# A change to a kernel

A Trainium2 kernel in raw Bass. Each change is traced through the code before it is run; then its result is given, and at the end why.

## The inputs

From the reference program:

~~~python
D_MODEL = 1024
BATCH = 1
SEQ = 128
DEPTH = 2
DEC_BATCH = 1
DEC_SEQ = 512
PAST_LEN = 256
GRID_W = 64
HEAD_DIM = 64
MIX_WIDTH = D_MODEL
GROUP_WIDTH = MIX_WIDTH // 4
GROUP_HEADS = GROUP_WIDTH // HEAD_DIM
GLA_HEADS = GROUP_HEADS
GLA_LOWRANK = 16
GLA_TAU = 16.0
GLA_CHUNK = 64
SWA_HEADS = GROUP_HEADS
SWA_KV_HEADS = 2
SWA_WINDOW = 128
SWA_BLOCK = 128
NA_HEADS = GROUP_HEADS
NA_KH = 8
NA_KW = 16
GDN_HEADS = GROUP_HEADS
GDN_CONV = 3
GDN_CHUNK = 64
D_FF = 2816
N_EXPERTS = 8
TOP_K = 2
D_FF_EXPERT = 1024
N_DENSE = (DEPTH + 1) // 2
N_MOE = DEPTH // 2
ROPE_BASE = 10000.0
CTX_BLOCK = 128
EPS = 1e-6
NEG_INF = -1e30
SWA_KV_WIDTH = SWA_KV_HEADS * HEAD_DIM
IN_SPLITS = [GROUP_WIDTH] * 4 + [GLA_LOWRANK] * 2 + [GROUP_WIDTH, SWA_KV_WIDTH, SWA_KV_WIDTH] + [GROUP_WIDTH] * 3 + [GROUP_WIDTH] * 4 + [GDN_HEADS] * 4
IN_COLS = sum(IN_SPLITS)
kernel_name = 'hybrid_parallel_heads_diffusion_step'
~~~

The reference program's inputs, by name, type and shape:

~~~text
x_prompt: float32 [1, 128, 1024]
x_sample: float32 [1, 512, 1024]
cache_swa_k: float32 [1, 2, 2, 256, 64]
cache_swa_v: float32 [1, 2, 2, 256, 64]
cache_na_k: float32 [1, 2, 4, 256, 64]
cache_na_v: float32 [1, 2, 4, 256, 64]
state_gla: float32 [1, 2, 2, 4, 64, 64]
state_gdn: float32 [1, 2, 2, 4, 64, 64]
c: float32 [1, 1024]
c_ctx: float32 [1024]
w_mod: float32 [2, 1024, 6144]
b_mod: float32 [2, 6144]
norm1_g: float32 [2, 1024]
norm2_g: float32 [2, 1024]
w_in: float32 [2, 1024, 3376]
w_out: float32 [2, 1024, 1024]
gla_wup: float32 [2, 2, 16, 256]
gla_bup: float32 [2, 2, 256]
gla_onorm: float32 [2, 64]
swa_qnorm: float32 [2, 64]
swa_knorm: float32 [2, 64]
swa_sink: float32 [2, 4]
na_qnorm: float32 [2, 64]
na_knorm: float32 [2, 64]
na_rpb: float32 [2, 4, 15, 31]
gdn_conv: float32 [2, 3, 768]
gdn_alog: float32 [2, 2, 4]
gdn_dtbias: float32 [2, 2, 4]
gdn_onorm: float32 [2, 64]
ffn_w1: float32 [1, 1024, 2816]
ffn_w3: float32 [1, 1024, 2816]
ffn_w2: float32 [1, 2816, 1024]
moe_router: float32 [1, 1024, 8]
moe_w1: float32 [1, 8, 1024, 1024]
moe_w3: float32 [1, 8, 1024, 1024]
moe_w2: float32 [1, 8, 1024, 1024]
~~~

## The kernel

This version passes the check below. Parts that the changes do not touch are left out, as marked.

~~~python
from contextlib import ExitStack
import numpy as np
import concourse.bass as bass
from concourse import mybir
F32 = mybir.dt.float32
BF16 = mybir.dt.bfloat16
F16 = mybir.dt.float16
ALU = mybir.AluOpType
ACT = mybir.ActivationFunctionType
AX = mybir.AxisListType
P = 128
D = 1024
KT = D // P
NP_TOK, NS_TOK = 128, 512
T = NP_TOK + NS_TOK
# ... lines 16 to 18 left out
L = 64
PAST = 256
# ... lines 21 to 23 left out
NE = 8
WCOL = 256
SLOT = KT * WCOL
NSLOT = 4
W_SCALE = 512.0
N_MOD, N_IN, N_OUT = 6 * D // WCOL, 12, D // WCOL
DENSE_ITEMS = FF // WCOL
EXPERT_ITEMS = 4
CAP = 128
# ... lines 33 to 36 left out
V_COLS = 384
AQ, AK, AV, SMALL, AR, SQ, SK, NQ, NK, DQ, DK, DV, DR = 0, 2, 4, 6, 7, 9, 11, 12, 14, 16, 18, 20, 22
NBLK = 24
R_BETA, R_DEC = 32, (64, 96)
C_N1, C_N2, C_BMOD, C_BUP, C_AON, C_SQN, C_SKN, C_SINK, C_NQN, C_NKN, C_CONV, C_ALOG, C_DTB, C_DON, C_EPS, C_ONE, \
    C_ZERO = 0, 8, 16, 64, 68, 69, 70, 71, 75, 76, 77, 95, 96, 97, 98, 99, 100
NPAR = 101
OA, OB, OC, OD = 0, 2, 4, 6
def build(nc, A):
    with ExitStack() as ctx:
        def sb(name, shape, dt=F32):
            return ctx.enter_context(nc.sbuf_tensor(name, shape, dt))
        def sem(name):
            return ctx.enter_context(nc.semaphore(name))
        xT = sb("xT", [P, KT, T])
        hT = sb("hT", [P, KT, T])
        pj = sb("pj", [P, NBLK, T])
        vtok = sb("vtok", [P, 5, V_COLS])
# ... lines 55 to 57 left out
        ident = sb("ident", [P, P])
# ... lines 59 to 65 left out
        swamask = sb("swamask", [P, 3 * P])
        nmask = sb("nmask", [P, 2, L])
        ck = sb("ck", [P, 3, PAST])
        cv = sb("cv", [P, 2, V_COLS])
        st_a = [sb(f"st_a{s}", [P, 2, 2, L]) for s in range(2)]
        st_d = [sb(f"st_d{s}", [P, 2, 2, L]) for s in range(2)]
        par = sb("par", [P, DEPTH, NPAR])
# ... lines 73 to 76 left out
        cols = sb("cols", [P, 32])
        att = sb("att", [P, 16])
        rt = sb("rt", [P, KT, NE])
        tri = sb("tri", [P, NE, NE], BF16)
        before = sb("before", [P, P], BF16)
        tokid = sb("tokid", [P, 5], F16)
        block_expert = sb("block_expert", [P, BLOCKS], mybir.dt.int32)
        ps = ctx.enter_context(nc.psum_tensor("ps", [P, 8 * 512], F32))
        cossin = hT[:, 6:8, 0:NS_TOK]
        cE = hT[:, :, 0:2]
        wk = work[:, :, :].rearrange("p a b -> p (a b)")
        scr = scan[:, :, :].rearrange("p a b -> p (a b)")
        rpb = pj[:, 0:8, :].rearrange("p a b -> p (a b)")[:, 0:4 * 16 * L].rearrange(
            "p (h m c) -> p h m c", h=4, m=16)
        def tmp(n):
            return wk[:, n * T:(n + 1) * T]
        def pair(n):
            return ps[:, (n % 4) * 1024:(n % 4) * 1024 + T]
        def bank(n, w=512):
            return ps[:, n * 512:n * 512 + w]
        def halves(region, n):
            return region.bitcast(F16)[:, 0:n], region.bitcast(F16)[:, n:2 * n]
        def split_slot(phase, n):
            at = (wk[:, 0:SLOT], wk[:, SLOT:2 * SLOT], scr[:, 0:SLOT], scr[:, SLOT:2 * SLOT])
            return halves(at[n % (4 if phase == "ffn" else 2)], SLOT)
        def split_h(phase):
            region = pj[:, 16:24, :].rearrange("p a b -> p (a b)") if phase == "ffn" else scr
# ... lines 104 to 108 left out
            nc.tensor.matmul(out, w[0], x[1], start=False, stop=False)
            return nc.tensor.matmul(out, w[1], x[0], start=False, stop=stop)
        def slot3(n):
            return ring[:, n % NSLOT, :].rearrange("p (k c) -> p k c", k=KT)
        def slot2(n):
            return ring[:, n % NSLOT, :].rearrange("p (c n) -> p c n", c=2)
        c_loaded = sem("c_loaded")
        consts_loaded = sem("consts_loaded")
        w_loaded = [sem(f"w_loaded{i}") for i in range(NSLOT)]
        w_used = sem("w_used")
        w_loaded += [sem(f"w_loaded{i}") for i in range(NSLOT, NRING)]
        x_loaded = [sem(f"x_loaded{i}") for i in range(2)]
        y_back = [sem(f"y_back{i}") for i in range(5)]
        meeting = sem("meeting")
        names = """front_sq front_sum front_r decay_ready decay_read decay_in decay_ln blocks_ready ht_ready
            m_high m_used m_done s_ready e_ready t_ready hd_high hd_low xt_ready xg_high xg_low
            y_free y_stored oh_ready tab_mm tab_ready xk_mm xk_free diag_ready rt_logits rt_shift rt_exp rt_chosen
# ... lines 126 to 133 stand in the diff
        block = ctx.enter_context(nc.Block())
        met = {"pe": 0, "dve": 0, "act": 0}
        def meet(who, eng):
            met[who] += 1
            eng.drain().then_inc(meeting, 1)
            eng.wait_ge(meeting, 3 * met[who])
        base_mod = [0, 0]
        base_in, base_out, base_ffn = [0, 0], [0, 0], [0, 0]
        n = 0
        for l in range(DEPTH):
            base_mod[l] = n
            n += N_MOD
            base_in[l] = n
            n += N_IN + 2
            base_out[l] = n
            n += N_OUT
# ... lines 150 to 157 left out
        M_AT = {x: n for n, x in enumerate(MSEQ)}
# ... lines 159 to 161 left out
        hrows = nc.dram_tensor("hrows", (T, D), F32, kind="Internal").ap()
        yslots = nc.dram_tensor("yslots", (BLOCKS * CAP, D), F32, kind="Internal").ap()
# ... lines 164 to 197 left out
        def split_act(act, phase):
            hi, lo = split_h(phase)
            for a in range(0, KT, 4):
                nc.scalar.copy(hi[:, a:a + 4, :], hT[:, a:a + 4, :]).then_inc(S["h_high"], 1)
        def split_dve(dve, phase):
            hi, lo = split_h(phase)
            for a in range(0, KT, 4):
                n_h["dve"] += 1
                dve.wait_ge(S["h_high"], n_h["dve"])
                nc.vector.tensor_tensor(lo[:, a:a + 4, :], hT[:, a:a + 4, :], hi[:, a:a + 4, :], ALU.subtract)
# ... lines 208 to 212 left out
        def sigmoid(act, l, out, x, scale=1.0):
            zero, one = par[:, l, C_ZERO:C_ZERO + 1], par[:, l, C_ONE:C_ONE + 1]
            nc.scalar.activation(out, x, ACT.Exp, bias=zero, scale=-scale)
            act.drain()
            nc.scalar.activation(out, out, ACT.Ln, bias=one, scale=1.0)
            act.drain()
            return nc.scalar.activation(out, out, ACT.Exp, bias=zero, scale=-1.0)
        MROW = 2 * N_MOD
        PAD = MROW - 2
        padded = wk[:, 0:KT * (MROW + PAD)].rearrange("p (k c) -> p k c", k=KT)
        mrows = wk[0:MROW, 1024:1024 + WCOL]
        def mod_pe(pe, l):
            pe.wait_ge(S["c_padded"], l + 1)
            for j in range(N_MOD):
                pe.wait_ge(w_loaded[(base_mod[l] + j) % NSLOT], 16 * uses(base_mod[l] + j))
                w = slot3(base_mod[l] + j)
                for k in range(KT):
                    mm = nc.tensor.matmul(ps[0:MROW, 0:WCOL], padded[:, k, PAD - 2 * j:PAD - 2 * j + MROW], w[:, k, :],
# ... lines 231 to 267 left out
        def norm_dve(dve, call, early):
# ... lines 269 to 275 left out
            for k in range(0, KT + 2, 2):
                if k < KT:
                    nc.vector.tensor_tensor(hT[:, k:k + 2, :], xT[:, k:k + 2, :],
                                            rstd.unsqueeze(1).to_broadcast([P, 2, T]), ALU.mult).then_inc(S["normed_v"], 1)
# ... lines 280 to 294 left out
        def norm_act(act, call, l, early):
# ... lines 296 to 301 left out
            nc.scalar.activation(rstd, rstd, ACT.Exp, bias=par[:, l, C_ZERO:C_ZERO + 1],
                                 scale=-0.5).then_inc(S["rstd_ready"], 1)
            for k in range(1, KT, 2):
                act.wait_ge(S["normed_v"], call * (KT // 2) + k // 2 + 1)
                for s, (a, b) in enumerate(STREAMS):
                    nc.scalar.activation(hT[:, k, a:b], hT[:, k, a:b], ACT.Identity,
                                         bias=mod[:, 24 * w + k, s:s + 1], scale=s1[:, w, k, s:s + 1])
# ... lines 309 to 327 left out
        def product_pe(pe, l, j):
# ... lines 329 to 339 left out
            else:
                h, t = divmod(j - NBLK, 5)
                n, at, c1 = base_in[l] + N_IN + h, slice(t * P, t * P + P), (WCOL, V_COLS - WCOL)[h]
# ... lines 343 to 372 left out
        def decay_act(act, l):
# ... lines 374 to 376 left out
            nc.scalar.activation(gla_buf, gla_buf, ACT.Ln, bias=par[:, l, C_ONE:C_ONE + 1],
                                 scale=1.0).then_inc(S["decay_ln"], 1)
# ... lines 379 to 388 left out
        def decay_last_act(act, l):
            act.wait_ge(S["decay_scanned"], l + 1)
            for d in range(2):
                nc.scalar.activation(gla_dl[:, 2 * d:2 * d + 2], decay[d][:, :, (L - 1 if d == 0 else 0)::L], ACT.Exp,
                                     bias=par[:, l, C_ZERO:C_ZERO + 1], scale=1.0 / 16)
# ... lines 394 to 439 left out
        def gla_exp_act(act, l, it):
# ... lines 441 to 443 left out
            for d in range(2):
                c = decay[d][:, :, gla_step(it, d)[2]]
                nc.scalar.activation(w4(A_E1)[:, d], c, ACT.Exp, bias=zero, scale=1.0 / 16)
                ins = nc.scalar.activation(w4(A_KI)[:, d], c, ACT.Exp, bias=zero, scale=-1.0 / 16)
            ins.then_inc(S["gla_exp"], 1)
        def gla_front_dve(dve, l, it):
# ... lines 450 to 452 left out
            for d in range(2):
                at = gla_step(it, d)[2]
# ... lines 455 to 459 left out
            for d in range(2):
                a = gla_step(it, d)[1]
                ins = nc.vector.tensor_tensor(w4(A_KE)[:, d], w4(A_KI)[:, d],
                                              gla_dl[:, 2 * d:2 * d + 2, a:a + 1].to_broadcast([P, 2, L]), ALU.mult)
            ins.then_inc(S["gla_front"], 1)
        def gla_front_pe(pe, l, it):
# ... lines 466 to 472 left out
            for d in range(2):
                at = gla_step(it, d)[2]
# ... lines 475 to 482 left out
        def gla_mask_dve(dve, l, it):
            dve.wait_ge(S["gla_pf"], 10 * l + it + 1)
            ins = nc.vector.tensor_tensor(w4(A_AM), bank(4)[:, 0:256].rearrange("p (d g c) -> p d g c", d=2, g=2),
                                          incl[:], ALU.mult)
            ins.then_inc(S["gla_masked"], 1)
        def gla_copy_act(act, l, it):
# ... lines 489 to 491 left out
            nc.scalar.copy(gla_buf[:, 256 * 6:256 * 8], bank(5)).then_inc(S["gla_copied"], 1)
# ... lines 493 to 508 left out
        def gla_state_dve(dve, l, it):
            dve.wait_ge(S["gla_pm"], 10 * l + it + 1)
            dve.drain()
            for d in range(2):
                s, a, at = gla_step(it, d)
# ... lines 514 to 518 left out
                ins = nc.vector.tensor_tensor(o, o, gla_oc(d)[:, 0], ALU.add)
            ins.then_inc(S["gla_state"], 1)
        HALVES = (slice(0, 64), slice(64, 128))
# ... lines 522 to 526 left out
        def s_sum_pe(pe, l, i):
# ... lines 528 to 532 left out
            nc.tensor.matmul(bank(7)[:, 0:b - a], blk[:, :], vt[:, a:b], start=True, stop=True).then_inc(S["front_sum"], 1)
        def s_ln_act(act, l, i):
            act.wait_ge(S["front_sum"], 6 * l + i + 1)
            a, b = PIECE4[i]
            nc.scalar.activation(vt[:, a:b], bank(7)[:, 0:b - a], ACT.Ln, bias=par[:, l, C_EPS:C_EPS + 1],
                                 scale=1.0 / L).then_inc(S["front_ln"], 1)
            if i == 3:
                act.drain()
                nc.scalar.activation(vt, vt, ACT.Exp, bias=par[:, l, C_ZERO:C_ZERO + 1], scale=-0.5).then_inc(S["front_r"], 1)
        def s_apply_dve(dve, l):
# ... lines 543 to 547 left out
            dve.drain().then_inc(S["rope_ready"], 1)
        def rope_pe(pe, l, b):
            pe.wait_ge(S["rope_ready"], l + 1)
            if b:
                pe.wait_ge(S["rope_free"], 3 * l + b)
            nc.tensor.matmul(bank(7), rot[:, :], pj[:, SQ + b, NP_TOK:T], start=True, stop=True).then_inc(S["rope_out"], 1)
        def rope_dve(dve, l, b):
            dve.wait_ge(S["rope_out"], 3 * l + b + 1)
# ... lines 556 to 559 left out
            nc.vector.tensor_tensor(x, x, bank(7), ALU.add).then_inc(S["rope_free"], 1)
# ... lines 561 to 576 left out
        def n_ln_act(act, l, i):
# ... lines 578 to 581 left out
            ins.then_inc(S["front_ln"], 1)
            if i == 1:
# ... lines 584 to 586 left out
                nc.scalar.activation(tail, tail, ACT.Exp, bias=zero, scale=-0.5).then_inc(S["front_r"], 1)
# ... lines 588 to 598 left out
        def conv_dve(dve, l, q):
# ... lines 600 to 612 left out
            dve.drain().then_inc(S["conv_ready"], 1)
        def conv_exp_act(act, l, q):
            act.wait_ge(S["conv_ready"], 3 * l + q + 1)
            if q == 2:
                act.wait_ge(S["conv_sq"], 2 * l + 1)
            sigmoid(act, l, CONV_E[q], pj[:, 2 * q:2 * q + 2, :]).then_inc(S["conv_exp"], 1)
        def conv_silu_dve(dve, l, q):
            dve.wait_ge(S["conv_exp"], 3 * l + q + 1)
# ... lines 621 to 635 left out
        def conv_norm_act(act, l, q):
# ... lines 637 to 641 left out
            nc.scalar.activation(r, r, ACT.Exp, bias=par[:, l, C_ZERO:C_ZERO + 1], scale=-0.5).then_inc(S["conv_r"], 1)
# ... lines 643 to 668 left out
        def spread_act(act, l, n):
            act.wait_ge(S["spread_ready"], 2 * l + n + 1)
            for j in range(1, 4, 2):
                nc.scalar.copy(scan[:, 4 - 4 * n + j, :], pair(j)).then_inc(S["spread_free_a"], 1)
# ... lines 673 to 772 left out
        def scan_out_dve(dve, l):
# ... lines 774 to 789 left out
            dve.wait_ge(S["gate_exp"], l + 1)
# ... lines 791 to 802 left out
        def scan_out_act(act, l):
            meet("act", act)
            sigmoid(act, l, pj[:, DQ:DQ + 2, :], pj[:, AR:AR + 2, :])
            sigmoid(act, l, pj[:, DK:DK + 2, :], pj[:, DR:DR + 2, :]).then_inc(S["gate_exp"], 1)
# ... lines 807 to 811 left out
            nc.scalar.activation(r, r, ACT.Exp, bias=par[:, l, C_ZERO:C_ZERO + 1], scale=-0.5).then_inc(S["hn_r"], 1)
# ... lines 813 to 821 left out
        def interleave(early, late):
            n, at = 0, {}
# ... lines 824 to 831 left out
        PE_AT = interleave([(x,) for x in EARLY], [(x,) for x in LATE])
        DVE_AT, ACT_AT = interleave(DVE_EARLY, DVE_LATE), interleave(ACT_EARLY, ACT_LATE)
        def gdn_wait(eng, kind, l, w, name):
            at = {"gdn_mm": PE_AT, "gdn_el": DVE_AT, "gdn_cp": ACT_AT}[kind]
            eng.wait_ge(S[kind], l * len(at) + at[w, name])
# ... lines 837 to 876 left out
        def cols_pe(pe, l):
            for a in range(10):
                at = slice(a * L, a * L + L)
# ... lines 880 to 902 left out
        def cols_act(act, l):
            act.wait_ge(S["gdn_cols_in"], l + 1)
            nc.scalar.activation(pj[:, SMALL, 416:536], pj[:, SMALL, 256:376], ACT.Exp,
                                 bias=par[:, l, C_ZERO:C_ZERO + 1]).then_inc(S["gdn_cols_ex"], 1)
# ... lines 907 to 909 left out
        def gdn_pe(pe, l, w, x):
            K, Q, V = ((lambda h, g, at, r=r: pj[h, r + g, at]) for r in (DK, DQ, DV))
            if x == "P":
                if w >= 2:
                    gdn_wait(pe, "gdn_el", l, w - 2, "s1")
                for d, g, m, u, h in gunits():
                    at, c = gchunk(w, d, m), slice(L * u, L * u + L)
# ... lines 917 to 945 left out
            elif x == "NQ":
                gdn_wait(pe, "gdn_cp", l, w, "wk")
# ... lines 948 to 971 left out
        def gdn_act(act, l, w, i, late):
            zero = par[:, l, C_ZERO:C_ZERO + 1]
            x = (LATE if late else EARLY)[i]
            if x == "P":
# ... lines 976 to 985 left out
                nc.scalar.activation(gbuf(w, G_E), gbuf(w, G_E), ACT.Exp, bias=zero, scale=-1.0).then_inc(S["gdn_cp"], 1)
            elif x[0] == "U" and x != "U0":
                gdn_wait(act, "gdn_mm", l, w, x)
                nc.scalar.copy(gbuf(w, G_US), gbank(w, 0)).then_inc(S["gdn_cp"], 1)
            elif x == "W":
                gdn_wait(act, "gdn_mm", l, w, "W")
                nc.scalar.copy(gbuf(w, G_W, 1024), ps[:, (4 * (w % 2) + 2) * 512:(4 * (w % 2) + 4) * 512]).then_inc(S["gdn_cp"], 1)
            elif x == "NQ":
                gdn_wait(act, "gdn_mm", l, w, "NQ")
# ... lines 995 to 1000 left out
        def gdn_dve(dve, l, w, i, late):
            tt = nc.vector.tensor_tensor
            x = (LATE if late else EARLY)[i]
            ident8 = eye.unsqueeze(1).to_broadcast([P, 8, L])
# ... lines 1005 to 1018 left out
            elif x == "U0":
                gdn_wait(dve, "gdn_mm", l, w, "U0")
                tt(g8(G_X), ident8, gbank(w, 0).rearrange("p (u c) -> p u c", u=8), ALU.subtract).then_inc(S["gdn_el"], 1)
            elif x[0] == "U":
# ... lines 1023 to 1025 left out
                if v < 5:
                    ins = level(w, v + 1)
                if v == 1:
                    tt(gbuf(w, G_QK).rearrange("p (d u c) -> p d u c", d=2, u=4),
                       gbank(w, 1).rearrange("p (d u c) -> p d u c", d=2, u=4),
                       incl[:, :, 0, :].unsqueeze(2).to_broadcast([P, 2, 4, L]), ALU.mult)
                    dve.drain()
                    tt(gbuf(w, G_QK), gbuf(w, G_QK), gbuf(w, G_E), ALU.mult).then_inc(S["gdn_el"], 1)
                elif v == 2:
                    kb = gbuf(w, G_KB, 1024).rearrange("p (d g n k c) -> p d k g n c", d=2, g=2, n=2, k=2)
                    for d in range(2):
                        tt(kb[:, d, 0], gdir4(gbank(w, 3), d), gcols(c_beta, w, d), ALU.mult)
                        ins = tt(kb[:, d, 1], gdir4(gbank(w, 2), d), gcols(c_egb, w, d), ALU.mult)
                    ins.then_inc(S["gdn_el"], 1)
                elif v == 3:
                    for d in range(2):
                        ins = tt(gdir4(gbuf(w, G_KE), d), gdir4(gbank(w, 2), d), gcols(c_kec, w, d), ALU.mult)
                    ins.then_inc(S["gdn_el"], 1)
                elif v == 4:
                    ins.then_inc(S["gdn_el"], 1)
                else:
                    for d in range(2):
                        ins = tt(gdir(gbuf(w, G_QD), d), gdir(gbuf(w, G_QD), d), pj[:, DQ:DQ + 2, gtok(w, d)], ALU.mult)
                    ins.then_inc(S["gdn_el"], 1)
            elif x[0] == "X":
                v = int(x[1])
                gdn_wait(dve, "gdn_mm", l, w, x)
                for d in range(2):
                    half = slice(256 * d, 256 * d + 256)
# ... lines 1055 to 1058 left out
                    ins = tt(y, y, blocks_of(gbank(w, 1)[:, 256 + 128 * d:384 + 128 * d], v), ALU.subtract)
                ins.then_inc(S["gdn_el"], 1)
            elif x == "NQ":
                gdn_wait(dve, "gdn_mm", l, w, "NQ")
                tt(gbuf(w, G_QD), gbuf(w, G_QD), gbank(w, 1), ALU.subtract).then_inc(S["gdn_el"], 1)
            elif x[0] == "C":
# ... lines 1065 to 1068 left out
                for d in range(2):
                    m = n if d == 0 else 1 - n
                    for g in range(2):
                        st, c = st_d[s][:, d, g], L * (2 * d + g)
                        nc.vector.scalar_tensor_tensor(st, st, gcol(c_gl, w, d, g, m), gbank(w, 2)[:, c:c + L],
                                                       ALU.mult, ALU.add)
                    o = hT[:, OD:OD + 2, gchunk(w, d, m)]
                    ins = tt(o, o, gbank(w, 3)[:, 2 * L * d:2 * L * d + 2 * L].rearrange("p (g c) -> p g c", g=2), ALU.add)
                ins.then_inc(S["gdn_el"], 1)
# ... lines 1078 to 1080 left out
                    if w > 0:
                        gdn_pe(pe, l, w - 1, LATE[i])
                    if w < NW:
                        gdn_pe(pe, l, w, EARLY[i])
        def gdn_all_act(act, l):
            for w in range(NW + 1):
                for i in range(8):
                    if w > 0:
                        gdn_act(act, l, w - 1, i, True)
                    if w < NW:
                        gdn_act(act, l, w, i, False)
        def gdn_all_dve(dve, l):
            cols_end_dve(dve, l)
            dve.drain()
            for w in range(NW + 1):
                for i in range(8):
                    if w > 0:
# ... lines 1098 to 1236 stand in the diff
            hp = split_h("mix")
            for d in range(KT):
                n = base_out[l] + d // 2
                pe.wait_ge(w_used, n + 1)
                if d >= 4:
                    pe.wait_ge(S["out_free"], l * KT + d - 3)
                w = w3k(split_slot("mix", n))
                m = slice(d % 2 * P, d % 2 * P + P)
                for a, b in PIECES:
                    for k in range(KT):
                        mm = mm3(pair(d)[:, a:b], [x[:, k, m] for x in w], [x[:, k, a:b] for x in hp],
                                 k == 0, k == KT - 1)
                mm.then_inc(S["out_ready"], 1)
            meet("pe", pe)
        def out_act(act, l):
            for i in range(N_OUT):
                if i >= 2:
                    act.wait_ge(S["out_ready"], l * KT + 2 * (i - 1))
                split_hi(act, "mix", base_out[l] + i)
            meet("act", act)
        def residual(d, src, g):
            for s, (a, b) in enumerate(STREAMS):
                ins = nc.vector.scalar_tensor_tensor(xT[:, d, a:b], src[:, a:b], mod[:, g + d, s:s + 1],
                                                     xT[:, d, a:b], ALU.mult, ALU.add)
            return ins
        def out_dve(dve, l):
            split_lo(dve, "mix", base_out[l])
            split_lo(dve, "mix", base_out[l] + 1)
            for d in range(KT):
                dve.wait_ge(S["out_ready"], l * KT + d + 1)
                residual(d, pair(d), 16).then_inc(S["out_free"], 1)
# ... lines 1268 to 1271 left out
        vt = vtok[:, :, :].rearrange("p a b -> p (a b)")
        hf = hT[:, :, :].rearrange("p a b -> p (a b)")
        lg3 = wk[:, 0:5 * NE].rearrange("p (t e) -> p t e", t=5)
        ge3 = wk[:, 64:64 + 5 * NE].rearrange("p (t e) -> p t e", t=5)
        chosen = wk[:, 128:128 + 5 * NE]
        cmp = wk[:, 256:256 + 5 * 64].rearrange("p (t e f) -> p t e f", t=5, e=NE)
        ceq = wk[:, 640:640 + 5 * 64].rearrange("p (t e f) -> p t e f", t=5, e=NE)
        nth = [wk[:, 1024 + 64 * c:1024 + 64 * c + 5 * NE] for c in range(2)]
        at_e = wk[:, 1152:1152 + 5 * NE]
        picked = [wk[:, 1216 + 64 * c:1216 + 64 * c + 5 * NE] for c in range(4)]
        before32 = wk[:, 1664:1664 + P]
# ... lines 1283 to 1299 left out
        def msplit(n):
            at = (wk[:, 0:SLOT], wk[:, SLOT:2 * SLOT], scr[:, 0:SLOT], scr[:, SLOT:2 * SLOT], flat[:, 0:SLOT],
                  flat[:, 12288:12288 + SLOT])
            return halves(at[n % NRING], SLOT)
        def xin(b):
            return (scr, wk)[b % 2][:, 2 * SLOT:2 * SLOT + D]
# ... lines 1306 to 1312 left out
        def router_pe(pe):
            for t in range(5):
                for k in range(KT):
                    mm = nc.tensor.matmul(ps[:, t * NE:(t + 1) * NE], hT[:, k, t * P:(t + 1) * P], rt[:, k, :],
                                          start=(k == 0), stop=(k == KT - 1))
            mm.then_inc(S["rt_logits"], 1)
            for g in range(10):
                if g == 7:
                    pe.wait_ge(S["rt_chosen"], 1)
                    for t in range(6):
                        for u in range(min(t + 1, 5)):
                            mm = nc.tensor.matmul(ps[:, t * NE:(t + 1) * NE], before32 if u == t else ones[:, :],
# ... lines 1325 to 1329 left out
                for j in range(4):
                    k = 4 * (g % 2) + j
                    mm = nc.tensor.transpose(bank(1 + g % 7)[:, j * P:(j + 1) * P], hT[:, k, t * P:(t + 1) * P], ident[:, :])
                mm.then_inc(S["ht_ready"], 1)
        def router_act(act):
            def copy(g):
                act.wait_ge(S["ht_ready"], g + 1)
                nc.scalar.copy(htok[:, g // 2, 512 * (g % 2):512 * (g % 2) + 512], bank(1 + g % 7)).then_inc(S["hrow_copied"], 1)
# ... lines 1338 to 1340 left out
            nc.scalar.activation(wk[:, 64:64 + 5 * NE], wk[:, 0:5 * NE], ACT.Exp,
                                 bias=par[:, 1, C_ZERO:C_ZERO + 1]).then_inc(S["rt_exp"], 1)
            for g in range(3, 10):
                copy(g)
        def router_dve(dve):
# ... lines 1346 to 1359 left out
            tt(lg3, lg3, att[:, 0:5].unsqueeze(2).to_broadcast([P, 5, NE]), ALU.subtract).then_inc(S["rt_shift"], 1)
# ... lines 1361 to 1370 left out
            blocks, base, end, t0 = (small[:, 32 + NE * j:40 + NE * j] for j in range(4))
# ... lines 1372 to 1424 left out
        def onehot_dve(dve, b):
            if b >= 1:
                dve.wait_ge(S["tab_mm"], b)
            for j in range(10):
                ins = nc.vector.tensor_scalar(onehot[:, j, :], count_up, float(CAP * b), slot_f[:, j:j + 1], ALU.add, ALU.is_equal)
            ins.then_inc(S["oh_ready"], 1)
# ... lines 1431 to 1437 left out
        def tab_dve(dve, b):
            dve.wait_ge(S["tab_mm"], b + 1)
            nc.vector.tensor_copy(tab[:, b:b + 1], bank(2)[:, 0:1]).then_inc(S["tab_ready"], 1)
# ... lines 1441 to 1450 left out
        def x_act(act, b):
            for g in range(2):
                act.wait_ge(S["xt_ready"], 2 * b + g + 1)
                nc.scalar.copy(xg[0][:, 4 * g:4 * g + 4, :].rearrange("p k s -> p (k s)"), bank(2 + g)).then_inc(S["xg_high"], 1)
        def x_dve(dve, b):
            for g in range(2):
                dve.wait_ge(S["xg_high"], 2 * b + g + 1)
                at = slice(4 * g, 4 * g + 4)
                nc.vector.tensor_tensor(xg[1][:, at, :].rearrange("p k s -> p (k s)"), bank(2 + g),
                                        xg[0][:, at, :].rearrange("p k s -> p (k s)"), ALU.subtract).then_inc(S["xg_low"], 1)
# ... lines 1461 to 1473 left out
        def extra_act(act, b):
# ... lines 1475 to 1478 left out
            if b > 10:
                s, half = (b - 11) // 2, (b - 11) % 2
                for j in range(4):
                    ins = nc.scalar.activation(diag[:, j, :], ident[:, :], ACT.Identity, bias=par[:, 1, C_ZERO:C_ZERO + 1],
                                               scale=mod[:, 40 + 4 * half + j, s:s + 1])
                ins.then_inc(S["diag_ready"], 1)
# ... lines 1485 to 1489 left out
            nc.scalar.copy(dst, bank(3)).then_inc(S["xk_free"], 1)
# ... lines 1491 to 1566 left out
        def silu_act(act, q):
# ... lines 1568 to 1570 left out
            nc.scalar.activation(e_buf(q), bank(4 + q % 2)[:, 0:256], ACT.Silu, bias=par[:, 1, C_ZERO:C_ZERO + 1],
                                 scale=1.0 / W_SCALE).then_inc(S["s_ready"], 1)
        def hid_act(act, q):
            act.wait_ge(S["t_ready"], q + 1)
            nc.scalar.copy(hid_buf(q)[0].rearrange("p c s -> p (c s)"), bank(6 + q % 2)[:, 0:256]).then_inc(S["hd_high"], 1)
        def y_act(act, b):
# ... lines 1577 to 1579 left out
            for half in range(2):
                nc.scalar.copy(y_sb[:, 512 * half:512 * half + 512], bank(half)).then_inc(S["y_free"], 1)
        def moe_act(act):
# ... lines 1583 to 1605 left out
            for t in range(5):
                act.wait_ge(y_back[t], 32)
                nc.scalar.activation(ybuf(t, 0), ybuf(t, 0), ACT.Identity, bias=par[:, 1, C_ZERO:C_ZERO + 1],
                                     scale=gates[:, t:t + 1]).then_inc(S["y_scaled"], 1)
# ... lines 1610 to 1613 left out
        def hid_dve(dve, q):
            dve.wait_ge(S["hd_high"], q + 1)
            hi, lo = (x.rearrange("p c s -> p (c s)") for x in hid_buf(q))
            nc.vector.tensor_tensor(lo, bank(6 + q % 2)[:, 0:256], hi, ALU.subtract).then_inc(S["hd_low"], 1)
        def moe_dve(dve):
# ... lines 1619 to 1639 left out
            for t in range(5):
# ... lines 1641 to 1646 left out
                nc.vector.tensor_tensor(y, y, xtok[:, t, :], ALU.add).then_inc(S["y_summed"], 1)
        def act_buf(i):
            return w3k(halves(pj[:, 8 + 2 * (i % 2):10 + 2 * (i % 2), :].rearrange("p a b -> p (a b)"), 2 * T), 2)
        def up_pe(pe, n, q0):
# ... lines 1651 to 1653 left out
            for c in range(2):
                for i in range(2):
# ... lines 1656 to 1662 left out
                    mm.then_inc(S["f_ready"], 1)
        def down_pe(pe, n, item, q0):
# ... lines 1665 to 1668 left out
            for d in range(KT):
# ... lines 1670 to 1675 left out
                mm.then_inc(S["f_ready"], 1)
        def up_act(act, item, q0):
            for c in range(2):
                q = q0 + 2 * c
                act.wait_ge(S["f_ready"], q + 1)
# ... lines 1681 to 1683 left out
        def up_dve(dve, item, q0):
            hi, lo = act_buf(item)
            for c in range(2):
# ... lines 1687 to 1692 left out
                dve.wait_ge(S["f_ready"], q + 2)
# ... lines 1694 to 1699 left out
        def down_dve(dve, q0):
            for d in range(KT):
                dve.wait_ge(S["f_ready"], q0 + d + 1)
# ... lines 1703 to 1731 left out
        def ffn_act(act, l):
            def split(n, after):
                if after is not None:
                    act.wait_ge(S["f_ready"], after)
# ... lines 1736 to 1766 left out
        def _(sp):
# ... lines 1768 to 1783 left out
            for l in range(DEPTH):
# ... lines 1785 to 1790 left out
                sp.wait_ge(S["mixer_d_done"], l + 1)
# ... lines 1792 to 1987 left out
    par = np.zeros((P, DEPTH, NPAR), f32)
# ... lines 1989 to 2047 left out
~~~

## The check

Each version is built for the chip and then run in the instruction-level simulator with its race detector on. The run must end, and the outputs must be finite and agree with the reference within bounds. A version can fail by a data race, a semaphore race, a deadlock, NaN or inf, wrong values, a read of memory that it has not written, or a refusal by the build. The simulator fills memory that was never written with NaN and refuses most reads of bytes that still belong to an earlier tile.

## Change 1, to the kernel above

~~~diff
--- before.py
+++ after.py
@@ -126,8 +126,8 @@
             rt_rank slots_ready hrow_copied hrow_stored y_scaled y_summed c_padded row_in row_exp row_scanned
             spread_ready spread_free_v spread_free_a conv_sq conv_sum conv_r ssq_in ssq_out rstd_ready
             normed_v prod_ready prod_free_v prod_free_a hn_sq hn_sum hn_r w_high h_high h_low proj_done
-            conv_ready conv_exp gate_exp rope_ready rope_out sc_ready lg_ready p_ready pn_ready pt_ready
-            pt_copied pv_ready pv_free mixer_a_done mixer_d_done rpb_loaded out_ready out_free f_ready
+            conv_ready conv_exp gate_exp rope_ready rope_out sc_ready lg_ready p_ready pt_ready
+            pt_copied pv_ready lg_read r_ready o_ready ot_ready ot_free mixer_a_done mixer_d_done rpb_loaded out_ready out_free f_ready
             f_free f_exp hid_ready out_stored states_out new_kv cache_in attn_done gdn_cols gdn_cols_in gdn_cols_ex gdn_mm gdn_el gdn_cp front_ln rope_free decay_scanned gla_exp gla_front gla_pf
             gla_masked gla_copied gla_pm gla_state""".split()
         S = {n: sem(n) for n in names}
@@ -1098,139 +1098,170 @@
                         gdn_dve(dve, l, w - 1, i, True)
                     if w < NW:
                         gdn_dve(dve, l, w, i, False)
-        def attn_units():
+        def attn_pairs():
             for t in range(5):
                 for kind in "BC":
-                    for h in range(4):
+                    for i in range(2):
                         if kind == "B":
-                            p, q, k, o, c, vc = h // 2, SQ + h % 2, SK, OB + h % 2, 0, L * (h // 2)
+                            q, k, o, c, vc = SQ + i, SK, OB + i, 0, (0, L)
+                            heads = (i, i + 2)
                             loc = [0] if t == 0 else list(range(max(1, t - 1), min(4, t + 1) + 1))
                         else:
-                            p, q, k, o, c, vc = h % 2, NQ + h // 2, NK + h // 2, OC + h // 2, 1 + h // 2, P + L * h
+                            q, k, o, c, vc = NQ + i, NK + i, OC + i, 1 + i, (P + 2 * L * i, P + 2 * L * i + L)
+                            heads = (2 * i, 2 * i + 1)
                             loc = [0] if t == 0 else [1, 2, 3, 4]
-                        yield dict(t=t, kind=kind, h=h, hs=slice(64 * p, 64 * p + 64), q=q, k=k, o=o, c=c, vc=vc,
-                                   loc=loc, ctx=0 if t == 0 else 2, nl=P * len(loc), n=P * len(loc) + (PAST if t else 0))
-        UN = list(attn_units())
-        NU = len(UN)
+                        yield dict(t=t, kind=kind, heads=heads, q=q, k=k, o=o, c=c, vc=vc, loc=loc, ctx=0 if t == 0 else 2,
+                                   nl=P * len(loc), n=P * len(loc) + (PAST if t else 0))
+        PAIRS = list(attn_pairs())
+        NPR = len(PAIRS)
+        NU = 2 * NPR
+        lbufs = wk[:, 0:3200].rearrange("p (u c) -> p u c", u=4)
+        def lpair(i):
+            return lbufs[:, 2 * (i % 2):2 * (i % 2) + 2, :]
         def lbuf(u):
-            return wk[:, (u % 3) * 800:(u % 3) * 800 + 800]
+            return lbufs[:, u % 4, :]
         def ptbuf(u):
-            return wk[:, 2400 + (u % 2) * 768:2400 + (u % 2) * 768 + 768]
-        def attn_scores(pe, u, base):
-            x = UN[u]
+            return scr[:, (u % 4) * 768:(u % 4) * 768 + 768]
+        def osb(i):
+            return scr[:, 3072 + P * (i % 2):3072 + P * (i % 2) + P]
+        def att_rec(i):
+            return cols[:, 2 * (i % 3):2 * (i % 3) + 2]
+        def pair_scores_pe(pe, l, i):
+            x = PAIRS[i]
+            if i:
+                pe.wait_ge(S["lg_read"], l * NPR + i)
+            at, kv = slice(x["t"] * P, x["t"] * P + P), slice(x["loc"][0] * P, (x["loc"][-1] + 1) * P)
+            for p, h in enumerate(HALVES):
+                mm = nc.tensor.matmul(bank(p)[:, 0:x["nl"]], pj[h, x["q"], at], pj[h, x["k"], kv], start=True, stop=True)
+            if x["ctx"]:
+                for p, h in enumerate(HALVES):
+                    mm = nc.tensor.matmul(bank(2 + p)[:, 0:PAST], pj[h, x["q"], at], ck[h, x["c"], :], start=True, stop=True)
+            mm.then_inc(S["sc_ready"], 1)
+        def probs_pe(pe, l, u):
+            if not 0 <= u < NU:
+                return
+            pe.wait_ge(S["p_ready"], l * NU + u + 1)
+            if u:
+                pe.wait_ge(S["pt_copied"], l * NU + u)
+            for j in range(PAIRS[u // 2]["n"] // P):
+                mm = nc.tensor.transpose(ps[:, 4 * 512 + j * P:4 * 512 + (j + 1) * P], lbuf(u)[:, j * P:(j + 1) * P], ident[:, :])
+            mm.then_inc(S["pt_ready"], 1)
+        def pv_pe(pe, l, u):
+            if not 0 <= u < NU:
+                return
+            x = PAIRS[u // 2]
+            pe.wait_ge(S["pt_copied"], l * NU + u + 1)
             if u >= 2:
-                pe.wait_ge(S["lg_ready"], base + u - 1)
-            q = pj[x["hs"], x["q"], x["t"] * P:(x["t"] + 1) * P]
-            b = 2 * (u % 2)
-            mm = nc.tensor.matmul(bank(b)[:, 0:x["nl"]], q,
-                                  pj[x["hs"], x["k"], x["loc"][0] * P:(x["loc"][-1] + 1) * P], start=True, stop=True)
-            if x["ctx"]:
-                mm = nc.tensor.matmul(bank(b + 1)[:, 0:PAST], q, ck[x["hs"], x["c"], :], start=True, stop=True)
-            mm.then_inc(S["sc_ready"], 1)
-        def attn_pv(pe, u, base):
-            x = UN[u]
-            pe.wait_ge(S["pt_copied"], base + u + 1)
-            if u >= 2:
-                pe.wait_ge(S["pv_free"], base + u - 1)
-            vs = [vtok[:, t, x["vc"]:x["vc"] + L] for t in x["loc"]] + [cv[:, j, x["vc"]:x["vc"] + L]
-                                                                       for j in range(x["ctx"])]
+                pe.wait_ge(S["o_ready"], l * NU + u - 1)
+            vc = x["vc"][u % 2]
+            vs = [vtok[:, t, vc:vc + L] for t in x["loc"]] + [cv[:, j, vc:vc + L] for j in range(x["ctx"])]
             for j, v in enumerate(vs):
-                mm = nc.tensor.matmul(bank(6 + u % 2)[x["hs"], 0:P], v, ptbuf(u)[:, j * P:(j + 1) * P],
+                mm = nc.tensor.matmul(bank(6 + u % 2)[:, 0:L], ptbuf(u)[:, j * P:(j + 1) * P], v,
                                       start=(j == 0), stop=(j == len(vs) - 1))
             mm.then_inc(S["pv_ready"], 1)
+        def joined_pe(pe, l, i):
+            if not 0 <= i < NPR:
+                return
+            pe.wait_ge(S["o_ready"], l * NU + 2 * i + 2)
+            pe.wait_ge(S["lg_read"], l * NPR + min(i + 4, NPR))
+            if i:
+                pe.wait_ge(S["ot_free"], l * NPR + i)
+            nc.tensor.transpose(bank(3)[:, PAST:PAST + P], osb(i), ident[:, :]).then_inc(S["ot_ready"], 1)
         def attn_pe(pe, l):
-            base = l * NU
             pe.wait_ge(S["cache_in"], 80 * (l + 1))
-            attn_scores(pe, 0, base)
-            attn_scores(pe, 1, base)
-            for u in range(NU):
-                if u + 2 < NU:
-                    attn_scores(pe, u + 2, base)
-                pe.wait_ge(S["pn_ready"], base + u + 1)
-                if base + u > 0:
-                    pe.wait_ge(S["pt_copied"], base + u)
-                for j in range(UN[u]["n"] // P):
-                    mm = nc.tensor.transpose(ps[:, 4 * 512 + j * P:4 * 512 + (j + 1) * P],
-                                             lbuf(u)[:, j * P:(j + 1) * P], ident[:, :])
-                mm.then_inc(S["pt_ready"], 1)
-                if u > 0:
-                    attn_pv(pe, u - 1, base)
-            attn_pv(pe, NU - 1, base)
+            pair_scores_pe(pe, l, 0)
+            for i in range(NPR + 3):
+                joined_pe(pe, l, i - 3)
+                if i + 1 < NPR:
+                    pair_scores_pe(pe, l, i + 1)
+                probs_pe(pe, l, 2 * i - 1)
+                pv_pe(pe, l, 2 * i - 3)
+                pv_pe(pe, l, 2 * i - 2)
+                probs_pe(pe, l, 2 * i)
             meet("pe", pe)
+        def logits_dve(dve, l, i):
+            x = PAIRS[i]
+            lg, nl, n, a = lpair(i), x["nl"], x["n"], 4 * (i % 2)
+            if i >= 2:
+                dve.wait_ge(S["pt_ready"], l * NU + 2 * i - 2)
+            sc = ps[:, 0:1024].rearrange("p (u c) -> p u c", u=2)[:, :, 0:nl]
+            if x["t"] == 0:
+                ins = nc.vector.tensor_scalar(lg[:, :, 0:nl], sc, L ** -0.5, None, ALU.mult)
+            elif x["kind"] == "B":
+                m0 = (x["loc"][0] - x["t"] + 1) * P
+                nc.vector.scalar_tensor_tensor(lg[:, :, 0:nl], sc, L ** -0.5,
+                                               swamask[:, m0:m0 + nl].unsqueeze(1).to_broadcast([P, 2, nl]), ALU.mult, ALU.add)
+            else:
+                m0, h = 7 - 2 * (x["t"] - 1), x["heads"][0]
+                bias = rpb[:, h:h + 2, m0:m0 + 8, :].rearrange("p h m c -> p h (m c)")
+                nc.vector.scalar_tensor_tensor(lg[:, :, 0:nl], sc, L ** -0.5, bias, ALU.mult, ALU.add)
+            if x["ctx"]:
+                ins = nc.vector.tensor_scalar(lg[:, :, nl:n], ps[:, 1024:2048].rearrange("p (u c) -> p u c", u=2)[:, :, 0:PAST],
+                                              L ** -0.5, None, ALU.mult)
+            ins.then_inc(S["lg_read"], 1)
+            w = n
+            if x["kind"] == "B":
+                c = C_SINK + x["heads"][0]
+                nc.vector.tensor_copy(lg[:, :, n:n + 1], par[:, l, c:c + 3:2].unsqueeze(2))
+                w = n + 1
+            dve.drain()
+            nc.vector.tensor_reduce(att[:, a:a + 2], lg[:, :, 0:w], AX.X, ALU.max)
+            dve.drain()
+            nc.vector.tensor_scalar(att[:, a + 2:a + 4], att[:, a:a + 2], -1.0, None, ALU.mult).then_inc(S["lg_ready"], 1)
         def attn_dve(dve, l):
-            base = l * NU
             dve.wait_ge(S["rpb_loaded"], 16 * (l + 1))
             r3 = rpb.rearrange("p h m c -> p (h m) c")
             nc.vector.tensor_tensor(r3, r3, nmask[:, 0, :].unsqueeze(1).to_broadcast([P, 64, L]), ALU.mult)
             dve.drain()
             nc.vector.tensor_tensor(r3, r3, nmask[:, 1, :].unsqueeze(1).to_broadcast([P, 64, L]), ALU.add)
             dve.drain()
-            def logits(u):
-                x = UN[u]
-                if u >= 3:
-                    dve.wait_ge(S["pt_ready"], base + u - 2)
-                dve.wait_ge(S["sc_ready"], base + u + 1)
-                lg, b, nl, n = lbuf(u), 2 * (u % 2), x["nl"], x["n"]
-                if x["t"] == 0:
-                    nc.vector.tensor_scalar(lg[:, 0:nl], bank(b)[:, 0:nl], L ** -0.5, None, ALU.mult)
-                elif x["kind"] == "B":
-                    m0 = (x["loc"][0] - x["t"] + 1) * P
-                    nc.vector.scalar_tensor_tensor(lg[:, 0:nl], bank(b)[:, 0:nl], L ** -0.5, swamask[:, m0:m0 + nl],
-                                                   ALU.mult, ALU.add)
-                else:
-                    t = x["t"] - 1
-                    bias = rpb[:, x["h"], 7 - 2 * t:15 - 2 * t, :].rearrange("p m c -> p (m c)")
-                    nc.vector.scalar_tensor_tensor(lg[:, 0:nl], bank(b)[:, 0:nl], L ** -0.5, bias, ALU.mult, ALU.add)
-                if x["ctx"]:
-                    nc.vector.tensor_scalar(lg[:, nl:n], bank(b + 1)[:, 0:PAST], L ** -0.5, None, ALU.mult)
-                w = n
-                if x["kind"] == "B":
-                    c = C_SINK + x["h"]
-                    nc.vector.tensor_copy(lg[:, n:n + 1], par[:, l, c:c + 1])
-                    w = n + 1
-                dve.drain()
-                a = 4 * (u % 3)
-                nc.vector.tensor_reduce(att[:, a + 3:a + 4], lg[:, 0:w], AX.X, ALU.max)
-                dve.drain()
-                nc.vector.tensor_scalar(att[:, a:a + 1], att[:, a + 3:a + 4], -1.0, None,
-                                        ALU.mult).then_inc(S["lg_ready"], 1)
-            def normalise(u):
-                a = 4 * (u % 3)
-                dve.wait_ge(S["p_ready"], base + u + 1)
-                nc.vector.reciprocal(att[:, a + 2:a + 3], att[:, a + 1:a + 2])
-                dve.drain()
-                n = UN[u]["n"]
-                nc.vector.tensor_scalar(lbuf(u)[:, 0:n], lbuf(u)[:, 0:n], att[:, a + 2:a + 3], None,
-                                        ALU.mult).then_inc(S["pn_ready"], 1)
-            for u in range(NU + 1):
-                if u < NU:
-                    logits(u)
-                if u > 0:
-                    normalise(u - 1)
+            for i in range(NPR + 4):
+                if i < NPR:
+                    dve.wait_ge(S["sc_ready"], l * NPR + i + 1)
+                if i >= 4:
+                    x = PAIRS[i - 4]
+                    dve.wait_ge(S["ot_ready"], l * NPR + i - 3)
+                    nc.vector.tensor_copy(hT[:, x["o"], x["t"] * P:(x["t"] + 1) * P],
+                                          bank(3)[:, PAST:PAST + P]).then_inc(S["ot_free"], 1)
+                if i < NPR:
+                    logits_dve(dve, l, i)
+                if 1 <= i <= NPR:
+                    dve.wait_ge(S["p_ready"], l * NU + 2 * i)
+                    a = 8 + 2 * ((i - 1) % 2)
+                    nc.vector.reciprocal(att_rec(i - 1), att[:, a:a + 2]).then_inc(S["r_ready"], 1)
             meet("dve", dve)
         def attn_act(act, l):
-            base = l * NU
+            def exp(u):
+                if 0 <= u < NU:
+                    x = PAIRS[u // 2]
+                    a, n = 4 * (u // 2 % 2) + 2 + u % 2, x["n"] + (x["kind"] == "B")
+                    z = 8 + 2 * (u // 2 % 2) + u % 2
+                    act.wait_ge(S["lg_ready"], l * NPR + u // 2 + 1)
+                    if u >= 4:
+                        act.wait_ge(S["r_ready"], l * NPR + u // 2 - 1)
+                    nc.scalar.activation(lbuf(u)[:, 0:n], lbuf(u)[:, 0:n], ACT.Exp, bias=att[:, a:a + 1],
+                                         accum_out=att[:, z:z + 1]).then_inc(S["p_ready"], 1)
+            def copy(u):
+                if 0 <= u < NU:
+                    n = PAIRS[u // 2]["n"]
+                    act.wait_ge(S["pt_ready"], l * NU + u + 1)
+                    if u >= 4:
+                        act.wait_ge(S["pv_ready"], l * NU + u - 3)
+                    nc.scalar.copy(ptbuf(u)[:, 0:n], ps[:, 4 * 512:4 * 512 + n]).then_inc(S["pt_copied"], 1)
             def output(u):
-                x = UN[u]
-                act.wait_ge(S["pv_ready"], base + u + 1)
-                nc.scalar.copy(hT[x["hs"], x["o"], x["t"] * P:(x["t"] + 1) * P],
-                               bank(6 + u % 2)[x["hs"], 0:P]).then_inc(S["pv_free"], 1)
-            for u in range(NU + 1):
-                if u < NU:
-                    a = 4 * (u % 3)
-                    n = UN[u]["n"] + (UN[u]["kind"] == "B")
-                    act.wait_ge(S["lg_ready"], base + u + 1)
-                    nc.scalar.activation(lbuf(u)[:, 0:n], lbuf(u)[:, 0:n], ACT.Exp, bias=att[:, a:a + 1],
-                                         accum_out=att[:, a + 1:a + 2]).then_inc(S["p_ready"], 1)
-                if u > 0:
-                    v = u - 1
-                    act.wait_ge(S["pt_ready"], base + v + 1)
-                    if v >= 2:
-                        output(v - 2)
-                    n = UN[v]["n"]
-                    nc.scalar.copy(ptbuf(v)[:, 0:n], ps[:, 4 * 512:4 * 512 + n]).then_inc(S["pt_copied"], 1)
-            output(NU - 2)
-            output(NU - 1)
+                if 0 <= u < NU:
+                    act.wait_ge(S["pv_ready"], l * NU + u + 1)
+                    act.wait_ge(S["r_ready"], l * NPR + u // 2 + 1)
+                    nc.scalar.activation(osb(u // 2)[:, L * (u % 2):L * (u % 2) + L], bank(6 + u % 2)[:, 0:L], ACT.Identity,
+                                         bias=par[:, l, C_ZERO:C_ZERO + 1],
+                                         scale=att_rec(u // 2)[:, u % 2:u % 2 + 1]).then_inc(S["o_ready"], 1)
+            for i in range(NPR + 2):
+                exp(2 * i)
+                copy(2 * i - 1)
+                exp(2 * i + 1)
+                copy(2 * i)
+                output(2 * i - 3)
+                output(2 * i - 2)
             act.drain().then_inc(S["attn_done"], 1)
             meet("act", act)
         def out_pe(pe, l):
~~~

### Trace

1. The hunks, in order.
 - Names: `pn_ready` and `pv_free` go; `lg_read r_ready o_ready ot_ready ot_free` arrive.
 - Units become 20 pairs (`NPR`), 40 units (`NU`).
 - Buffers: `lbufs` is wk 0..3200 as 4 x 800; `ptbuf` moves to scr as 4 x 768; `osb` is scr 3072..3328; `att_rec` is in `cols` 0..5.
 - PE: paired scores in banks 0 and 1 (local) and 2 and 3 (context); transposes in banks 4-5; PV turned round into banks 6/7 as [query, 64]; a joining transpose into bank 3, columns 256..383.
 - DVE: paired logits, reciprocals, and the copy into `hT`.
 - ACT: exp, the transpose copies, and the scaled output into `osb`.

2. Head mapping. The old kind B gave head h the values `p = h//2`, `SQ + h%2`, `vc = L*(h//2)`. The new pair i has heads (i, i+2), half 0 and half 1, and vc (0, L): equal. The old kind C had `p = h%2`, `NQ + h//2`, `P + L*h`; the new heads (2i, 2i+1) have vc P+2Li and that plus L: equal. `par[:, l, c:c+3:2]` takes sinks c and c+2, which match B. For bias, `m0 = 7-2(t-1)` is 7, 5, 3, 1, as before, over heads h and h+1. The joining transpose turns [query, 2 x 64] into 64+64 partitions, the halves that the old output wrote. The mapping holds.

3. Shapes and operands. For `sc`, [P,2,nl] spans two PSUM banks; the passing `residual(d, pair(d), ...)` also reads 640 columns over two banks, and the Trainium skill says one instruction may read several banks. Each `scalar_tensor_tensor` has one PSUM tensor, and the mask or bias is in SBUF, so the rule of at most one PSUM input holds. The largest width is 512+256 = 768 for C and 384+256+1 = 641 for B, within 800. The mask for t=1 covers 128..384 of 384 columns. `att` reaches index 11 of 16. `ins` is always bound: t=0 sets it, and every other t has ctx=2. scr reaches 3328, while `xin` already reaches 2*2048+1024. Nothing is illegal.

4. Does a later logits call overwrite lbuf or `att` in use? Pair i waits `pt_ready >= 2i-2`, so units 0..2i-3 have been transposed, which covers pair i-2. Its exps finished before that through `p_ready`. Example i=2: count 2, units 0 and 1. `att[a+2:a+4]` has the same guard. The accumulator z (8..11) is rewritten by exp(u), u>=4, after `r_ready >= u//2-1`; u=4 needs reciprocal 0. The guards are exact.

5. `att_rec` has three slots. Reciprocal k is issued on DVE at iteration k+1, after the wait `ot_ready >= k-2`, so joined(k-3) is done; that one waited for `o_ready >= 2(k-3)+2`, both outputs of pair k-3. Slot k%3 is therefore free. For k<3 it is first use.

6. PT and PV. probs(u) waits `pt_copied >= u`, so banks 4-5 are drained by ACT before PE writes again. copy(u) waits `pv_ready >= u-3`, so unit u-4 has been consumed. pv(u) waits `o_ready >= u-1`, so unit u-2 has left bank 6+u%2. Each PV group opens with start and runs unbroken in its own bank. The chunk order of `vs`, loc then context, matches the logits columns. The row sum includes the sink, and scaling by its reciprocal after PV equals scaling before.

7. osb, two slots: output(2i) overwrites what joined(i-2) reads. output(2i) waits `pv_ready >= 2i+1`; pv(2i) is issued in PE trip i+1, and joined(i-2) is issued first in that same trip. The Trainium skill says matmuls complete in program order, so the transpose has read osb. The slot is safe without its own semaphore.

8. Bank 3 is the shared one. Can the DVE copy of columns 256..383 meet a PE write? In DVE trip i the order is wait `sc_ready >= i+1`, wait `ot_ready >= i-3`, copy pair i-4, logits(i), `lg_read`. Joined(i-4) sits in PE trip i-1, then scores(i) follow; both are complete before the copy. The next bank 3 write is joined(i-3), which waits `lg_read >= i+1`, incremented after the copy on DVE, whose queue is strict FIFO. Scores(i+1) come after that. Scores(i) write only columns 0..255 with start, which clears bits and not data, so the transposed block survives. Can joined meet a DVE read of context scores? The same `lg_read` wait closes it. In the tail, `min(i+4, NPR)` caps at 20 and `ot_free >= i` orders joined(17..19) after copies 16..18. No collision is left.

9. Is `lg_read` on the second read enough for banks 0 and 1? The context read follows the local read in DVE order, and its completion follows too, since the next DVE op starts after the pipe empties. That closes.

10. Deadlock, first trips. PE: scores 0, scores 1 (lg_read 1), probs 0. Trip 1: scores 2 (lg_read 2), probs 1 (pt_copied 1), pv 0, probs 2 (p_ready 3, pt_copied 2). ACT trip 1: exp 2, copy 1, exp 3, copy 2, output 0 (r_ready 1, from DVE trip 1). Trip 2: scores 3, probs 3, pv 1, pv 2 (o_ready 1), probs 4. ACT trip 2: exp 4 (r_ready 1), copy 3, exp 5, copy 4, outputs 1 and 2. PE trip 3: joined 0 needs o_ready 2 and lg_read 4; logits 3 needs sc_ready 4 (trip 2) and pt_ready 4 (probs 3, trip 2). It advances.

11. Middle trip i: joined(i-3) needs lg_read i+1. Logits(i) needs sc_ready i+1, pt_ready 2i-2 (probs 2i-3) and ot_ready i-3 (joined i-4), all from PE trip i-1. o_ready 2i-4 comes from output(2i-5) in ACT trip i-1, whose copies need probs(2i-2), also trip i-1. Tail: probs 39 in trip 20, pv 39 in trip 21, output 39 in ACT trip 21, joined 19 in PE trip 22, copy 19 in DVE trip 23. No cycle, and counts per layer are 20 and 40, matching the `l *` bases.

12. Layer change and neighbours. ptbuf in scr is first written after pt_ready, behind DVE's, PE's and ACT's earlier work. `attn_done` now fires on ACT possibly before the last DVE copies into `hT`; PE reads of ck, cv and vtok and DVE reads of rpb are finished by then. Who waits on `attn_done`, and who else holds `cols`, is in lines left out. Consumers of hT on the compute engines follow `meet`, where DVE drains.

13. Weighing: every ring, bank and count printed closes. The riskiest new access is the joined block sharing bank 3 with context scores, closed by `pe.wait_ge(S["lg_read"], l * NPR + min(i + 4, NPR))` together with DVE's `sc_ready` wait before its copy. What remains open is the unseen use of `cols`, scr and `attn_done`. The forecast is a pass.

Verdict before the run: it passes the check (chance of passing: 83 in 100).

### Result

The version passed the check.

## Why change 1 passed

A near version failed with a data race:

~~~text
PsumBankConflict: PSUM bank conflict (core 0): DVE READ(ps) and the earlier PE WRITE(ps) both use PSUM bank 3, partitions 0-31, and nothing orders them: the earlier instruction is PE instruction #4278 and engine DVE is only synchronized with PE instructions through #4274.
Prior Instruction I-6882 :  PE Matmult out=[dt.float32@ps_set+1536:[[4096, 128], [1, 256]]] in=[dt.float32@ck_set+49152:[[768, 64], [1, 256]], dt.float32@pj_set+988928:[[15360, 64], [1, 128]]] start_tensor_calc=True stop_tensor_calc=True tile_size=(64, 128) tile_position=(64, 0)  update:S[sc_ready]++1
[cut]
~~~

From that version to this one:

~~~diff
--- before.py
+++ after.py
@@ -1185,5 +1185,4 @@
             if i >= 2:
                 dve.wait_ge(S["pt_ready"], l * NU + 2 * i - 2)
-            dve.wait_ge(S["sc_ready"], l * NPR + i + 1)
             sc = ps[:, 0:1024].rearrange("p (u c) -> p u c", u=2)[:, :, 0:nl]
             if x["t"] == 0:
@@ -1218,4 +1217,6 @@
             dve.drain()
             for i in range(NPR + 4):
+                if i < NPR:
+                    dve.wait_ge(S["sc_ready"], l * NPR + i + 1)
                 if i >= 4:
                     x = PAIRS[i - 4]
~~~

The weak point is PSUM bank 3, which has two users. `pair_scores_pe` writes context scores for the second head into `bank(2 + p)[:, 0:PAST]`, and `joined_pe` puts the transposed output in `bank(3)[:, PAST:PAST + P]`. The columns are disjoint, but the PSUM page rules by bank and 32-partition quadrant, so that does not help.

PE trip i-1 issues joined(i-4) and then scores(i). DVE trip i copies pair i-4 out of bank 3. `ot_ready` covers only the transpose. The wait `dve.wait_ge(S["sc_ready"], l * NPR + i + 1)`, placed before the copy, covers the scores too. The next bank 3 writer, joined(i-3), waits for `lg_read` >= i+1, which DVE raises after that copy.

The near version had the `sc_ready` wait inside `logits_dve`, after the copy. Its message shows this: a DVE read of bank 3, synchronized only through PE #4274, against PE #4278, a write from `ck` that updates `sc_ready`. The gap of four fits one transpose followed by four score matmuls. The printed part of the message does not name the DVE instruction, but the only DVE read of bank 3 there that had not waited for these scores is the `tensor_copy` into `hT`. Moving the wait up is the whole difference.

On a chip. No chip run of this version is shown, and a pass in the simulator leaves that open.

The trace in hindsight. The forecast was right, and step 8 decided it: it found the shared bank, cited both waits, and its counts (`lg_read` i+1, `sc_ready` i+1, cap at 20) recount correctly. Step 9 is false in "the next DVE op starts after the pipe empties": the VectorE page adds that a next op that is not held starts earlier. The two reads are ordered by the DVE's in-order queue, and `lg_read` sits on the later one. The trips in steps 10 and 11 recount: probs 39 in trip 20, pv 39 in 21, joined 19 in 22, copy 19 in 23.

Steps 12 and 13 left `attn_done`, `cols` and other scr use to left-out lines; the pass settles them for the simulator only.

To carry over. When a change gives a PSUM bank a second PE writer at other columns, check that each read of that bank waits for the last PE write issued there before it, not just for the producer of the columns read.
